# A change to a kernel

A Trainium2 kernel in raw Bass. Each change is traced through the code before it is run; then its result is given, and at the end why.

## The inputs

From the reference program:

~~~python
D_MODEL = 1024
BATCH = 1
SEQ = 512
DEPTH = 2
N_EVEN = (DEPTH + 1) // 2
N_ODD = DEPTH // 2
EPS = 1e-6
D_FF = 2816
N_MEM = 256
XA_HEADS = 4
XA_HEAD_DIM = D_MODEL // XA_HEADS
A_HEADS = 8
A_HEAD_DIM = 64
A_WIDTH = A_HEADS * A_HEAD_DIM
KV_RANK = 256
IDX_HEADS = 8
IDX_DIM = 64
TOPK_MAX = 256
Q_BLOCK = 128
B_WIDTH = D_MODEL - A_WIDTH
B_BLOCKS = 8
B_BLOCK_DIM = B_WIDTH // B_BLOCKS
CONV_W = 4
LRU_C = 8.0
EVEN_SPLITS = (A_WIDTH, KV_RANK, IDX_HEADS * IDX_DIM, IDX_DIM, IDX_HEADS, B_WIDTH, B_WIDTH)
EVEN_IN = sum(EVEN_SPLITS)
GLA_HEADS = 4
GLA_DK = D_MODEL // 2
GLA_DV = D_MODEL
GLA_DKH = GLA_DK // GLA_HEADS
GLA_DVH = GLA_DV // GLA_HEADS
GLA_GATE_RANK = 16
GLA_TAU = 16.0
GLA_CHUNK = 64
ODD_SPLITS = (GLA_DK, GLA_DK, GLA_DV, GLA_GATE_RANK, GLA_DV)
ODD_IN = sum(ODD_SPLITS)
N_FFN1_PRE, N_FFN1_POST, N_MIX_PRE, N_MIX_POST, N_XA_PRE, N_XA_POST, N_MEM_NORM, N_FFN2_PRE, N_FFN2_POST = range(9)
N_NORMS = 9
~~~

The reference program's inputs, by name, type and shape:

~~~text
x: float32 [1, 512, 1024]
mem: float32 [1, 256, 1024]
norms: float32 [2, 9, 1024]
ffn_w_gu: float32 [2, 2, 1024, 5632]
ffn_w_down: float32 [2, 2, 2816, 1024]
xa_w_q: float32 [2, 1024, 1024]
xa_w_kv: float32 [2, 1024, 2048]
xa_w_o: float32 [2, 1024, 1024]
ev_w_in: float32 [1, 1024, 2376]
ev_kv_norm: float32 [1, 256]
ev_w_uk: float32 [1, 256, 512]
ev_w_uv: float32 [1, 256, 512]
ev_conv_w: float32 [1, 4, 512]
ev_conv_b: float32 [1, 512]
ev_w_ra: float32 [1, 8, 64, 64]
ev_b_ra: float32 [1, 8, 64]
ev_w_ri: float32 [1, 8, 64, 64]
ev_b_ri: float32 [1, 8, 64]
ev_lam: float32 [1, 512]
ev_w_out: float32 [1, 1024, 1024]
od_w_in: float32 [1, 1024, 3088]
od_w_g2: float32 [1, 16, 512]
od_b_g: float32 [1, 512]
od_head_norm: float32 [1, 256]
od_w_out: float32 [1, 1024, 1024]
~~~

## The kernel

This version passes the check below. Parts that the changes do not touch are left out, as marked.

~~~python
import numpy as np
import concourse.bass as bass
from concourse import mybir
from contextlib import ExitStack
DM, SEQ, NMEM = 1024, 512, 256
DFF = 2816
P = 128
KT = DM // P
TT = SEQ // P
FT = DFF // P
MT = NMEM // P
EPS = 1e-6
UB = 8
UW = UB * P
# ... lines 15 to 19 left out
LRUT = 512 // P
CONV = 4
GH, GDK, GDV = 4, 128, 256
CH = 64
GR = 16
# ... lines 25 to 31 stand in the diff
UNITS = {
    "ffn": [("gate_up", 2 * FT), ("down", FT)],
    "even": [("q_idx", 4), ("kw_idx", 1), ("x_b", 4), ("c_kv", 2), ("q", 4), ("uk", 1), ("uv", 1), ("gate", 4),
             ("out", KT)],
    "cross": [("k", KT), ("v", KT), ("q", KT), ("out", KT)],
# ... lines 37 to 46 left out
    at, n = {}, 0
# ... lines 48 to 52 left out
def trunk(nc, parts, x, mem, wstream, cols, gains, post_gains, mem_gains, head_gain, w_ra, w_ri, w_g2, out):
    f32, f32r = mybir.dt.float32, mybir.dt.float32r
    ALU, ACT, AX = mybir.AluOpType, mybir.ActivationFunctionType, mybir.AxisListType
    U, _ = unit_starts(parts)
    NU = wstream.shape[0]
    NP = len(parts)
    ctx = ExitStack()
    with ctx:
        def sb(name, shape, dt=f32):
            return ctx.enter_context(nc.sbuf_tensor(name, shape, dt))
        def sem(name):
            return ctx.enter_context(nc.semaphore(name))
# ... lines 65 to 74 left out
        x_hi = sb("x_hi", [P, KT, SEQ], f32r)
        with ExitStack() as early:
            w_late_x = early.enter_context(nc.sbuf_tensor("w_late_x", [P, 2, UW], f32r))
        x_lo = sb("x_lo", [P, KT, SEQ], f32r)
# ... lines 79 to 83 left out
        with ExitStack() as own:
            def part_sb(name, shape, dt=f32):
                return own.enter_context(nc.sbuf_tensor(name, shape, dt))
            act_hi = part_sb("act_hi", [P, FT, SEQ], f32r)
            with ExitStack() as early:
                act_raw = early.enter_context(nc.sbuf_tensor("act_raw", [P, FT, SEQ], f32))
            act_lo = part_sb("act_lo", [P, FT, SEQ], f32r)
        with ExitStack() as own:
            def part_sb(name, shape, dt=f32):
                return own.enter_context(nc.sbuf_tensor(name, shape, dt))
            part_sb("act_first", [P, 2, SEQ])
            t_hi = part_sb("t_hi", [P, 4, KT // 2, SEQ // 2], f32r)
            t_lo = part_sb("t_lo", [P, 4, KT // 2, SEQ // 2], f32r)
            w_raw_odd = part_sb("w_raw_odd", [P, 2, UW])
        with ExitStack() as own:
            w_late = [own.enter_context(nc.sbuf_tensor(f"w_late{n}", [P, 2, UW], f32r)) for n in range(LATE)]
        with ExitStack() as own:
            def part_sb(name, shape, dt=f32):
                return own.enter_context(nc.sbuf_tensor(name, shape, dt))
# ... lines 103 to 124 left out
        with ExitStack() as own:
            def part_sb(name, shape, dt=f32):
                return own.enter_context(nc.sbuf_tensor(name, shape, dt))
# ... lines 128 to 151 left out
        with ExitStack() as own:
            def part_sb(name, shape, dt=f32):
                return own.enter_context(nc.sbuf_tensor(name, shape, dt))
# ... lines 155 to 170 left out
        ps = ctx.enter_context(nc.psum_tensor("ps", [P, 8, SEQ], f32))
        def bank(b):
            return ps[:, b, :]
# ... lines 174 to 176 left out
        w_free = sem("w_free")
# ... lines 178 to 191 left out
        x_hi_ready = sem("x_hi_ready")
        x_ready = sem("x_ready")
        stat_link = sem("stat_link")
        gu_free = sem("gu_free")
        silu_ready = sem("silu_ready")
        act_hi_ready = sem("act_hi_ready")
        xf_ready = sem("xf_ready")
        t_sum = sem("t_sum")
        t_hi_ready = sem("t_hi_ready")
        t_ready = sem("t_ready")
# ... lines 202 to 299 left out
        def weights(u, at=slice(None)):
            s = SLOT[u]
            if s >= SLOTS:
                place = w_late_x if s == SLOTS + LATE else (w_late_c if KIND[u] == "cross" else w_late)[s - SLOTS]
# ... lines 304 to 307 left out
        nffn = [sum(k == "ffn" for k, _, _ in parts[:i]) for i in range(NP)]
# ... lines 309 to 317 left out
        def proj_bank(i, t):
# ... lines 319 to 324 left out
            first = PT0[i, UNITS[parts[i][0]][0][0]]
            return bank(t - first if parts[i][0] in ("even", "gla") and t - first in (2, 3) else t % 2)
        def att_bank(i, w):
            return bank((PT0[i, "r"] + KT - 3 + w) % 2)
        def out_bank(i, hf, t):
            if parts[i][0] == "cross":
                return bank((6 - 4 * hf + t) % 8)
# ... lines 332 to 338 stand in the diff
        ATI = {"ffn": 0, "cross": XH * TT, "even": AH * TT, "gla": 0}
        ATO = {"ffn": 0, "cross": XH * 2, "even": 4, "gla": 0}
        A0 = [sum(ATI[k] for k, _, _ in parts[:i]) for i in range(NP)]
        O0 = [sum(ATO[k] for k, _, _ in parts[:i]) for i in range(NP)]
        def split_hi(act, v):
            act.wait_ge(w_in[RAW[v]], RAW_COUNT[v] * 16)
            if LAST_USE[v] is not None:
                act.wait_ge(w_free, LAST_USE[v] + 3)
            nc.scalar.activation(weights(v)[0], raw(v), ACT.Copy).then_inc(w_hi_ready, 1)
        def split_lo(dve, v):
            dve.wait_ge(w_hi_ready, v + 1)
            wh, wl = weights(v)
            nc.vector.tensor_tensor(wl, raw(v), wh.bitcast(f32), ALU.subtract).then_inc(w_ready, 1)
        HB = SEQ // 2
# ... lines 353 to 355 left out
        def moving(n):
            if n >= T1:
                return t_hi[:, n - T1, :, :], t_lo[:, n - T1, :, :]
            blocks = slice(0, KT // 2) if n == B11 else slice(KT // 2, KT)
            tokens = slice(HB, SEQ) if n == B22 else slice(0, HB)
            return x_hi[:, blocks, tokens], x_lo[:, blocks, tokens]
        def half_slots(i, first, n):
            s, c = (SLOT[U[i, "gate_up"]] + first // 2) % SLOTS, first % 2 * SEQ
            return w_hi[:, s, c:c + n * SEQ], w_lo[:, s, c:c + n * SEQ]
        def pair_raw(par):
            return (w_raw if par == 0 else w_raw_odd)[:, :, :].rearrange("p a b -> p (a b)")
        def sums(par):
# ... lines 368 to 378 stand in the diff
        g_both, u_second = tmp[:, 0, :], tmp[:, 1, 0:HB]
        K1, K2, K5, K3 = (tmp[:, 2 + n // 2, n % 2 * HB:(n % 2 + 1) * HB] for n in range(4))
        SEVENS = [nffn[i] * SEVEN - PLAIN for i in range(NP)]
        def three(dst, wh, wl, xh, xl, start, stop):
            nc.tensor.matmul(dst, wh, xh, start=start, stop=False)
            nc.tensor.matmul(dst, wh, xl, start=False, stop=False)
            return nc.tensor.matmul(dst, wl, xh, start=False, stop=stop)
        def unit_tile(pe, v, like, dst, xh, xl):
            pe.wait_ge(w_ready, v + 1)
            wh, wl = weights(like)
            for b in range(UB):
                at = slice(b * P, (b + 1) * P)
                last = three(dst, wh[:, at], wl[:, at], xh[:, b, :], xl[:, b, :], b == 0, b == UB - 1)
            last.then_inc(w_free, 1)
            return last
# ... lines 394 to 401 left out
        def stream_units():
            place = list(range(NU))
# ... lines 404 to 418 left out
        def _(sp):
# ... lines 420 to 425 left out
            for i, (kind, _, _) in enumerate(parts):
                for seg, k in UNITS[kind]:
                    for u in range(max(2, U[i, seg]), U[i, seg] + k):
                        if RAW[u] >= 2 and u < U[i, seg] + 2 * PLAIN + 4:
                            sp.wait_ge(w_free, U[i, seg] + 3)
# ... lines 431 to 442 left out
        def _(pool):
# ... lines 444 to 450 left out
            def even(i):
# ... lines 452 to 488 left out
                for v in range(U[i, "x_b"] + 3 + AHEAD, U[i, "q"] + 1 + AHEAD):
                    pool.wait_ge(w_hi_ready, v + 1)
                    pool.wait_ge(w_ready, v)
                    wh, wl = weights(v)
                    nc.gpsimd.tensor_tensor(wl, raw(v), wh.bitcast(f32), ALU.subtract).then_inc(w_ready, 1)
                    if v == U[i, "x_b"] + 3 + AHEAD:
                        fill(3)
                for c in range(LRUT):
                    T, R, Z = f_r[:, c, :], tmp[:, c, :], e_t[:, c % 2, :]
# ... lines 498 to 506 left out
                    nc.gpsimd.tensor_scalar(f_i[:, c, :], R, 2.0, -1.0, ALU.mult, ALU.add).then_inc(e["bv"], 1)
# ... lines 508 to 532 left out
        def _(act):
# ... lines 534 to 536 left out
            def post_square(i, hf, t):
# ... lines 538 to 540 left out
                else:
                    act.wait_ge(w_free, u0 + nu * (hf + 1) + 2)
# ... lines 543 to 561 left out
            def norm(i):
# ... lines 563 to 575 left out
                    nc.scalar.activation(stat[:, i, 16 + t:17 + t], stat[:, i, 12 + t:13 + t], ACT.Sqrt,
                                         bias=eps[:, 0:1]).then_inc(pre_root, 1)
                def upper(t):
                    for b in range(2):
                        act.wait_ge(xT_ready, 2 * TT * i + 2 * t + b + 1)
# ... lines 581 to 586 stand in the diff
                    nc.scalar.activation(c_kT[:, k, :], bank((PT0[i, "k"] + k) % 2)[:, 0:NMEM], ACT.Copy,
                                         scale=-(XD ** -0.5)).then_inc(p_free, 1)
                    split_hi(act, u + AHEAD)
                if parts[i][0] == "cross":
                    for t in range(TT):
                        post(i, t)
                    split_hi(act, U[i, "k"] + AHEAD - 1)
# ... lines 594 to 604 left out
                elif i == 0:
                    square(0)
                    square(1)
                    split_hi(act, 0)
                    upper(0)
                    upper(1)
                    split_hi(act, 1)
# ... lines 612 to 621 stand in the diff
                    post(i, 1)
# ... lines 623 to 635 stand in the diff
                    act.wait_ge(xs_ready, TT * (i + 1))
                    nc.scalar.dma_start(gain_bc[:, :], gains[i + 1:i + 2, :].to_broadcast([P, DM]))\
                        .then_inc(gain_in, 16)
                return upper
            def ffn(i):
                n0, u0, s0, d0 = nffn[i] * FT, U[i, "gate_up"], SEVENS[i], U[i, "down"]
                act.preload_act_table(ACT.Silu)
                def silu(j):
                    act.wait_ge(w_free, u0 + 2 * j + 4)
                    if j >= 2:
                        act.wait_ge(gu_free, n0 + j + 1)
# ... lines 647 to 660 stand in the diff
                        .then_inc(w_hi_ready, 1)
                def keep(it, par, place, src, n):
                    act.wait_ge(prod, pair_count(it, par, 5, 5 * s0 + (1, 2, 3, 4)[n]))
                    if n < 2:
                        act.wait_ge(g_sum, pair_count(it, par, 2, 2 * s0 + 1 + n))
                    else:
                        act.wait_ge(u_sum, pair_count(it, par, 1, s0 + 2))
                    nc.scalar.activation(place, bank(SETS[par][src])[:, 0:HB], ACT.Copy).then_inc(kept, 1)
# ... lines 669 to 671 left out
                def period(it, par):
                    nxt = (it + par, 1 - par)
                    keep(it, par, K1, 0, 0)
                    act.wait_ge(w_free, pair_count(it, par, 2, u0 + 3))
                    plain_upper(*nxt)
                    keep(it, par, K2, 0, 1)
                    keep(it, par, K5, 1, 2)
                    sum_upper(*nxt, 0)
                    keep(it, par, K3, 0, 3)
                    act.wait_ge(prod, pair_count(it, par, 5, 5 * s0 + 5))
                    sum_upper(*nxt, 1)
# ... lines 683 to 711 stand in the diff
                keep(it, par, K2, 0, 1)
                keep(it, par, K5, 1, 2)
# ... lines 714 to 720 stand in the diff
                act_upper(i, 1)
                split_hi(act, d0 + 3)
                output(i, "down", FT // 2)
            def act_upper(i, q):
                act.wait_ge(gu_free, nffn[i] * FT + 2 * q + 4)
                nc.scalar.activation(act_hi[:, 2 * q:2 * q + 2, :], act_raw[:, 2 * q:2 * q + 2, :], ACT.Copy)\
                    .then_inc(act_hi_ready, 1)
# ... lines 728 to 755 left out
            def output(i, seg, nu, ahead=0):
# ... lines 757 to 761 left out
                if parts[i][0] == "ffn":
                    act.wait_ge(gu_free, (nffn[i] + 1) * FT + 2)
# ... lines 764 to 777 left out
            def project(i, seg, n, dst, w=SEQ, func=ACT.Copy, at=0, first=0):
                u0, t0 = U[i, seg], PT0[i, seg]
                for j in range(first, n):
                    act.wait_ge(w_free, j + (u0 + 3))
# ... lines 782 to 786 left out
            def cross(i, upper):
                for hf in range(2):
# ... lines 789 to 793 left out
                    act.wait_ge(w_free, U[i, "v"] + 4 * hf + 6)
                    nc.scalar.activation(c_v_hi[:, :, hf * SEQ:(hf + 1) * SEQ], ps[:, 2 - 2 * hf:4 - 2 * hf, :],
                                         ACT.Copy).then_inc(v_hi, 1)
# ... lines 797 to 805 left out
                def query(j):
                    act.wait_ge(w_free, U[i, "q"] + j + 3)
                    nc.scalar.activation(c_q_hi[:, j % 4, :], proj_bank(i, PT0[i, "q"] + j), ACT.Copy).then_inc(q_hi, 1)
# ... lines 809 to 811 left out
                for m in range(N // 2 + 1):
# ... lines 813 to 828 left out
                    if 1 <= m < N // 2 + 1:
                        for step in (2 * m - 2, 2 * m - 1):
                            g, t = divmod(step, TT)
                            act.wait_ge(at_t, a0 + step + 1)
                            nc.scalar.activation(c_p_hi[:, g % 2, :, t * P:(t + 1) * P],
                                                 bank(2 + step % 2)[:, 0:MT * P].rearrange("p (k c) -> p k c", k=MT),
                                                 ACT.Copy).then_inc(at_pT, 1)
# ... lines 836 to 838 left out
            def outs(i, g):
                for o in range(2):
                    act.wait_ge(at_o, O0[i] + 2 * g + o + 1)
                    nc.scalar.activation(c_ohi[:, 2 * g + o, :], bank(4 + o), ACT.Copy).then_inc(at_ohi, 1)
            def even(i):
# ... lines 844 to 855 left out
                act.wait_ge(w_free, U[i, "kw_idx"] + 3)
# ... lines 857 to 859 left out
                nc.scalar.activation(e_k2[ID:2 * ID, :], bank(b)[0:ID, :], ACT.Copy).then_inc(p_free, 1)
                split_units(i, "kw_idx", 1)
                def project_one(seg, j, dst, at=0):
                    act.wait_ge(w_free, U[i, seg] + j + 3)
# ... lines 864 to 875 left out
                for k in range(2):
                    act.wait_ge(w_free, U[i, "c_kv"] + k + 3)
                    nc.scalar.activation(e_ck[:, k, :], proj_bank(i, PT0[i, "c_kv"] + k), ACT.Copy).then_inc(p_free, 1)
# ... lines 879 to 914 left out
                for k in range(2):
                    act.wait_ge(e["ckn"], k + 1)
                    nc.scalar.activation(e_ck_hi[:, k, :], e_ck[:, k, :], ACT.Copy).then_inc(e["ck_hi"], 1)
# ... lines 918 to 921 left out
                for n in range(4):
                    if n < 3:
                        act.wait_ge(e["uk_full"], n + 1)
                    else:
                        act.wait_ge(w_free, U[i, "uk"] + 3)
# ... lines 927 to 929 left out
                act.wait_ge(w_free, U[i, "uv"] + 3)
                nc.scalar.activation(e_v[:, :, :], ps[:, 2:6, :], ACT.Copy).then_inc(v_ready, 1)
                split_units(i, "uv", 1)
                a0, o0, N = A0[i], O0[i], AH * TT
                def upper_out(n):
                    half, j = divmod(n, 2)
                    act.wait_ge(at_o, o0 + n + 1)
                    nc.scalar.activation(x_hi[:, 2 * j:2 * j + 2, half * HT:(half + 1) * HT],
                                         bank(4 + n).rearrange("p (k c) -> p k c", k=2), ACT.Copy).then_inc(at_ohi, 1)
                for m in range(N // 2 + 1):
# ... lines 940 to 957 left out
                    if m >= 1:
                        for step in (2 * m - 2, 2 * m - 1):
                            g, t = even_step(step)
                            act.wait_ge(at_t, a0 + step + 1)
                            nc.scalar.activation(e_pT[:, g % 2, 0:t + 1, t * P:(t + 1) * P],
                                                 bank(2 + step % 2)[:, 0:(t + 1) * P]
                                                 .rearrange("p (k c) -> p k c", k=t + 1), ACT.Copy).then_inc(at_pT, 1)
# ... lines 965 to 982 left out
                    if m in (12, 14):
                        for c in (m - 12, m - 11):
                            act.wait_ge(e["y"], c + 1)
                            nc.scalar.activation(x_hi[:, 4 + c, :], e_xc[:, c, :], ACT.Copy).then_inc(e["y_hi"], 1)
# ... lines 987 to 989 left out
            def gla(i):
# ... lines 991 to 993 left out
                act.wait_ge(w_free, U[i, "g_lr"] + 3)
                nc.scalar.activation(g_lr[:, :], bank(PT0[i, "g_lr"] % 2)[0:GR, :], ACT.Copy).then_inc(p_free, 1)
# ... lines 996 to 1025 left out
                act.wait_ge(w_free, U[i, "v"] + 6)
                nc.scalar.activation(g_v[:, :, 0:SEQ], ps[:, 4:8, :], ACT.Copy).then_inc(v_ready, 1)
                split_units(i, "v", 3, GH)
                act.wait_ge(w_free, U[i, "v"] + 10)
                nc.scalar.activation(g_v[:, :, SEQ:2 * SEQ], ps[:, 0:4, :], ACT.Copy).then_inc(v_ready, 1)
# ... lines 1031 to 1072 left out
        def _(dve):
            dve.sem_inc(gu_free, 2)
# ... lines 1075 to 1088 left out
            def post(i, t):
                inv, ms, root = stat[:, i, 8 + t:9 + t], stat[:, i, 28 + t:29 + t], stat[:, i, 4 + t:5 + t]
                if feeds_selection(i):
                    dve.wait_ge(o_sq, TT * (2 * i - 1) + t + 1)
                    nc.vector.tensor_tensor(ms, stat[:, i, 24 + t:25 + t], ms, ALU.add).then_inc(full_ssq, 1)
# ... lines 1094 to 1103 left out
            def update(i, t, at=slice(None)):
                nc.vector.scalar_tensor_tensor(h[:, t, at], f[:, t, at], stat[:, i, 8 + t:9 + t], h[:, t, at],
                                               ALU.mult, ALU.add).then_inc(h_ready, 1)
            def norm(i):
# ... lines 1108 to 1126 left out
                def lower(t):
                    for b in range(2):
                        dve.wait_ge(x_hi_ready, 2 * TT * i + 2 * t + b + 1)
                        xh = x_hi[:, 4 * b:4 * b + 4, t * P:(t + 1) * P]
                        nc.vector.tensor_tensor(x_lo[:, 4 * b:4 * b + 4, t * P:(t + 1) * P],
                                                turn_bank(i, t, b).rearrange("p (k c) -> p k c", k=4),
                                                xh.bitcast(f32), ALU.subtract).then_inc(x_ready, 1)
# ... lines 1134 to 1193 left out
            def last_update():
                for t in range(TT - 1):
                    post(NP, t)
                    update(NP, t)
                post(NP, TT - 1)
                update(NP, TT - 1, slice(0, SEQ))
# ... lines 1200 to 1235 stand in the diff
                def plain_lower(it, par):
                    dve.wait_ge(w_hi_ready, pair_count(it, par, 2, u0 + 1))
# ... lines 1238 to 1247 stand in the diff
                    wh, wl = half_slots(i, 6, 1)
                    nc.vector.tensor_tensor(wl, pair_raw(par)[:, SEQ:UW], wh.bitcast(f32), ALU.subtract)\
                        .then_inc(w_ready, 1)
                def gate_first(it, par):
                    dve.wait_ge(kept, pair_count(it, par, 4, 4 * s0 + 1))
                    dve.wait_ge(w_free, pair_count(it, par, 2, u0 + 3))
                    nc.vector.tensor_tensor(g_both[:, 0:HB], bank(SETS[par][2])[:, 0:HB], K1, ALU.add).then_inc(g_sum, 1)
                def gate_second(it, par):
                    dve.wait_ge(prod, pair_count(it, par, 5, 5 * s0 + 5))
                    nc.vector.tensor_tensor(g_both[:, HB:SEQ], bank(SETS[par][1])[:, 0:HB], K2, ALU.add)\
                        .then_inc(g_sum, 1)
                def up_second(it, par):
                    dve.wait_ge(kept, pair_count(it, par, 4, 4 * s0 + 4))
                    nc.vector.tensor_tensor(u_second, K3, K5, ALU.add).then_inc(u_sum, 1)
                def pair_mul(it, par):
                    dve.wait_ge(silu_ready, pair_count(it, par, 1, n0 + 1))
# ... lines 1264 to 1269 left out
                    dve.wait_ge(w_free, pair_count(it, par, 2, u0 + 4))
                    b = SETS[par][0]
                    nc.vector.tensor_tensor(tile[:, :, 0:HB], ps[:, b:b + 1, 0:HB], tmp[:, 0:1, 0:HB], ALU.mult)\
                        .then_inc(gu_free, 1)
                def period(it, par, front):
                    nxt = (it + par, 1 - par)
                    front()
                    first_sums(*nxt)
                    second_sum(*nxt)
                    gate_first(it, par)
                    third_sum(*nxt)
                    plain_lower(*nxt)
                    sum_lower(*nxt, 0)
                    up_second(it, par)
# ... lines 1284 to 1315 stand in the diff
                gate_first(it, 0)
                third_sum(it, 1)
                plain_lower(it, 1)
                sum_lower(it, 1, 0)
                up_second(it, 0)
                gate_second(it, 0)
                sum_lower(it, 1, 1)
                last_lower(it, 1)
                with dve.Fori(PLAIN // 2, FT // 2 - 1) as it:
                    period(it, 1, lambda: pair_mul(it, 0))
# ... lines 1326 to 1337 stand in the diff
                act_lower(i, 1)
                split_lo(dve, d0 + 3)
                output(i, "down", FT // 2)
            def act_lower(i, q):
                dve.wait_ge(act_hi_ready, nffn[i] * (FT // 2) + q + 1)
                nc.vector.tensor_tensor(act_lo[:, 2 * q:2 * q + 2, :], act_raw[:, 2 * q:2 * q + 2, :],
                                        act_hi[:, 2 * q:2 * q + 2, :].bitcast(f32), ALU.subtract).then_inc(act_ready, 1)
            def mem_norm(i):
# ... lines 1346 to 1348 left out
                link(nc.vector.tensor_scalar(inv, c_stat[:, 0:MT], 1.0 / DM, EPS, ALU.mult, ALU.add))
# ... lines 1350 to 1355 left out
            def mem_lower(i):
                c = ncross[i + 1]
                for m in range(MT):
                    for b in range(2):
                        dve.wait_ge(memT_hi, 4 * c + 2 * m + b + 1)
                        nc.vector.tensor_tensor(c_mem_lo[:, 4 * b:4 * b + 4, m * P:(m + 1) * P],
                                                bank(4 + 2 * m + b).rearrange("p (k c) -> p k c", k=4),
                                                c_mem_hi[:, 4 * b:4 * b + 4, m * P:(m + 1) * P].bitcast(f32),
                                                ALU.subtract).then_inc(memT_used, 1)
# ... lines 1365 to 1390 left out
            def cross(i, lower):
                c = ncross[i]
                def key_lo(n):
                    dve.wait_ge(k_hi, 2 * c + n + 1)
                    at = slice(4 * n, 4 * n + 4)
                    nc.vector.tensor_tensor(c_k_lo[:, at, :], c_kT[:, at, :], c_k_hi[:, at, :].bitcast(f32),
                                            ALU.subtract).then_inc(k_lo, 1)
                def value_lo(hf):
                    dve.wait_ge(v_hi, 2 * c + hf + 1)
                    at = slice(hf * SEQ, (hf + 1) * SEQ)
                    nc.vector.tensor_tensor(c_v_lo[:, :, at], ps[:, 2 - 2 * hf:4 - 2 * hf, :],
                                            c_v_hi[:, :, at].bitcast(f32), ALU.subtract).then_inc(v_ready, 1)
# ... lines 1403 to 1414 left out
                def query(j):
                    dve.wait_ge(q_hi, KT * c + j + 1)
                    nc.vector.tensor_tensor(c_q_lo[:, j % 4, :], proj_bank(i, PT0[i, "q"] + j),
                                            c_q_hi[:, j % 4, :].bitcast(f32), ALU.subtract).then_inc(p_free, 1)
                    split_lo(dve, U[i, "q"] + j + AHEAD)
                def outs(g):
                    for o in range(2):
                        dve.wait_ge(at_ohi, O0[i] + 2 * g + o + 1)
                        nc.vector.tensor_tensor(c_olo[:, 2 * g + o, :], bank(4 + o),
                                                c_ohi[:, 2 * g + o, :].bitcast(f32), ALU.subtract).then_inc(at_olo, 1)
# ... lines 1425 to 1459 left out
            def even(i):
# ... lines 1461 to 1495 left out
                for n in range((TT - 1) * IH):
# ... lines 1497 to 1499 left out
                    wh, score = e_w[:, b + 1, hd:hd + 1], bank(index_bank[n % 6])[:, 0:w]
# ... lines 1501 to 1503 left out
                    else:
                        dve.wait_ge(e["acc"], n)
                        nc.vector.scalar_tensor_tensor(e_sc[:, b, 0:w], score, wh, e_sc[:, b, 0:w], ALU.mult, ALU.add).then_inc(e["acc"], 1)
# ... lines 1507 to 1526 left out
                for k in range(2):
                    dve.wait_ge(e["ck_hi"], k + 1)
                    nc.vector.tensor_tensor(e_ck_lo[:, k, :], e_ck[:, k, :], e_ck_hi[:, k, :].bitcast(f32),
                                            ALU.subtract).then_inc(e["ck_ready"], 1)
# ... lines 1531 to 1540 left out
                def lower_out(n):
# ... lines 1542 to 1544 left out
                    nc.vector.tensor_tensor(x_lo[:, 2 * j:2 * j + 2, at],
                                            bank(4 + n).rearrange("p (k c) -> p k c", k=2),
                                            x_hi[:, 2 * j:2 * j + 2, at].bitcast(f32), ALU.subtract).then_inc(at_olo, 1)
# ... lines 1548 to 1555 left out
                def lower_y(c):
                    dve.wait_ge(e["y_hi"], c + 1)
                    nc.vector.tensor_tensor(x_lo[:, 4 + c, :], e_xc[:, c, :], x_hi[:, 4 + c, :].bitcast(f32),
                                            ALU.subtract).then_inc(e["y_ready"], 1)
                dve.wait_ge(e["tri"], 1)
                sums = e_st[:, 0:16].rearrange("p (s k) -> p s k", k=4)
                for m in range(N // 2 + 1):
# ... lines 1563 to 1574 left out
                    if m < N // 2:
                        for step in (2 * m, 2 * m + 1):
# ... lines 1577 to 1581 left out
                            nc.vector.tensor_tensor_reduce(
                                out=e_p[:, step % 6, 0:w], in0=bank(step % 2)[:, 0:w],
                                in1=e_tri[:, :] if t == 0 else e_sc[:, t - 1, 0:w], scale=1.0, scalar=MASKED,
                                op0=ALU.add, op1=ALU.min, accum_out=e_st[:, c:c + 1]).then_inc(at_sm, 1)
# ... lines 1586 to 1607 left out
            def gla(i):
# ... lines 1609 to 1643 left out
                for w in range(TT * GH):
# ... lines 1645 to 1651 left out
                    for a in range(2):
# ... lines 1653 to 1661 left out
                        link(ins) if a == 0 and c != SEQ // CH - 2 else ins.then_inc(gs["S"], 1)
# ... lines 1663 to 1701 left out
            def gated_lower(T):
                for b in range(2):
                    dve.wait_ge(gs["y_hi"], 2 * T + b + 1)
                    y = tmp[:, 2 * (T % 2) + b, :].rearrange("p (k c) -> p k c", k=4)
                    nc.vector.tensor_tensor(x_lo[:, 4 * b:4 * b + 4, T * P:(T + 1) * P], y,
                                            x_hi[:, 4 * b:4 * b + 4, T * P:(T + 1) * P].bitcast(f32),
                                            ALU.subtract).then_inc(gs["y_ready"], 1)
            for i in range(NP):
                lower = norm(i)
                if parts[i][0] == "ffn":
                    ffn(i)
# ... lines 1713 to 1720 left out
        def _(pe):
            pe.sem_inc(w_free, 2)
            pe.wait_ge(consts, 5)
            def turn_x(i, t):
# ... lines 1725 to 1730 stand in the diff
                    for k in range(4):
                        last = nc.tensor.transpose(turn_bank(i, t, b)[:, k * P:(k + 1) * P],
                                                   f[:, t, (4 * b + k) * P:(4 * b + k + 1) * P], ident[:, :])
                    last.then_inc(xT_ready, 1)
# ... lines 1735 to 1737 left out
            def norm(i, banks):
                u0, h0 = U[i, UNITS[parts[i][0]][0][0]], SEQ // 2
                def half_unit(q, hf):
                    u = u0 + q
                    wh, wl = weights(u)
                    tokens = slice(hf * h0, (hf + 1) * h0)
# ... lines 1744 to 1749 stand in the diff
                            pe.wait_ge(f_ready, TT * (2 * i - 1) + banks[q] - first + 1)
                    for b in range(UB):
                        if q == 0 and b % 4 == 0:
                            pe.wait_ge(x_ready, 2 * TT * i + TT * (hf + 1) - (1 if b == 0 else 0))
                        at = slice(b * P, (b + 1) * P)
                        last = three(bank(banks[q])[:, tokens], wh[:, at], wl[:, at],
                                     x_hi[:, b, tokens], x_lo[:, b, tokens], b == 0, b == UB - 1)
# ... lines 1757 to 1772 left out
                half_unit(3, 0)
                for q in range(4):
                    half_unit(q, 1).then_inc(w_free, 1)
            def ffn(i):
# ... lines 1777 to 1786 stand in the diff
                    for b in range(KT // 2):
                        at = slice(b * P, (b + 1) * P)
                        first, final = start and b == 0, b == KT // 2 - 1
                        nc.tensor.matmul(dst, wh[:, at], xh[:, b, :], start=first, stop=False, skip_group_check=True)
                        nc.tensor.matmul(dst, wh[:, at], xl[:, b, :], start=False, stop=False, skip_group_check=True)
                        last = nc.tensor.matmul(dst, wl[:, at], xh[:, b, :], start=False, stop=final,
                                                skip_group_check=True)
                    return last
                def seven(it, par):
                    s0 = SEVENS[i]
                    a, b, c = (bank(n)[:, 0:HB] for n in SETS[par])
                    pe.wait_ge(gu_free, pair_count(it, par, 1, n0 + 1))
                    pe.wait_ge(w_ready, pair_count(it, par, 2, u0 + 1))
                    product(0, a, True).then_inc(prod, 1)
# ... lines 1801 to 1819 stand in the diff
                output(i, "down", FT // 2, act_hi, act_lo)
            def output(i, seg, nu, src_hi, src_lo, halves=(0, 1), tile_ready=None):
                u0, n0 = U[i, seg], nffn[i] * FT
                mem_next = i + 1 < NP and parts[i + 1][0] == "cross"
                def blocks(hf, q, t):
                    wh, wl = weights(u0 + hf * nu + q)
                    for j in range(2):
                        at = slice(j * SEQ, (j + 1) * SEQ)
                        ah, al = (a[:, 2 * q + j, t * P:(t + 1) * P] for a in (src_hi, src_lo))
                        last = streamed(out_bank(i, hf, t), ah, al, wh[:, at], wl[:, at],
                                        q + j == 0, q == nu - 1 and j == 1)
                    return last
                for hf in halves:
                    late = late_units(i) if hf else 0
                    if parts[i][0] == "ffn":
                        pe.wait_ge(gu_free, hf + n0 + FT + 1)
                    by_tile = 2 if tile_ready is not None and hf == 0 else 0
                    if by_tile:
                        pe.wait_ge(w_ready, u0 + by_tile)
                        for t in range(TT):
                            tile_ready(t)
                            for q in range(by_tile):
                                last = blocks(hf, q, t)
                                if t == TT - 1:
                                    last.then_inc(w_free, 1)
                    for q in range(by_tile, nu - late):
                        if parts[i][0] == "ffn":
                            pe.wait_ge(act_ready, nffn[i] * (FT // 2) + q + 1)
# ... lines 1848 to 1852 left out
                        last.then_inc(w_free, 1)
                        if q == 1 and mem_next and hf == 1:
                            mem_turn(i)
                    if late:
                        pe.wait_ge(w_ready, u0 + (hf + 1) * nu)
                        for t in range(TT):
                            for q in range(nu - late, nu):
                                last = blocks(hf, q, t)
                                if t == TT - 1:
                                    last.then_inc(w_free, 1)
# ... lines 1863 to 1879 left out
            def values(i, seg, group, units, off, xh, xl, tiles, b0):
                for q in range(units):
                    v = U[i, seg] + off + q
                    pe.wait_ge(w_ready, v + 1)
                    for j in range(2):
                        wh, wl = weights(v, slice(j * SEQ, (j + 1) * SEQ))
                        k = 2 * q + j
                        for t in range(tiles):
                            ah, al = (a[:, k, t * P:(t + 1) * P] for a in (xh, xl))
                            dst = bank(b0 + t)
                            first, final = k == 0, k == 2 * units - 1
                            last = streamed(dst, ah, al, wh, wl, first, final)
                    last.then_inc(w_free, 1)
# ... lines 1893 to 1902 left out
            def cross(i):
# ... lines 1904 to 1915 left out
                pe.wait_ge(x_ready, 2 * TT * (i + 1))
                a0, q0, u0, nu = A0[i], PT0[i, "q"], U[i, "out"], KT // 2
                N = XH * TT
                def query(n):
                    j, half = divmod(n, 2)
                    u = U[i, "q"] + j
                    wh, wl = weights(u)
# ... lines 1923 to 1929 left out
                    if half == 1:
                        last.then_inc(w_free, 1)
                def out_blocks(q, t):
                    wh, wl = weights(u0 + q)
# ... lines 1934 to 1955 left out
                def pieces(*which):
                    for q, t in which:
# ... lines 1958 to 1960 left out
                        if t == TT - 1:
                            last.then_inc(w_free, 1)
# ... lines 1963 to 2009 left out
            def even(i):
# ... lines 2011 to 2014 left out
                def blocks(seg, first, n):
                    for q in range(first, first + n):
# ... lines 2017 to 2021 left out
                        wh, wl = weights(u)
# ... lines 2023 to 2025 left out
                        if b == UB - 1:
                            last.then_inc(w_free, 1)
# ... lines 2028 to 2076 left out
                wh, wl = weights(u)
# ... lines 2078 to 2118 left out
                def out_tile(q, t):
# ... lines 2120 to 2124 left out
                    wh, wl = weights(u0 + q)
# ... lines 2126 to 2310 left out
~~~

## The check

Each version is built for the chip and then run in the instruction-level simulator with its race detector on. The run must end, and the outputs must be finite and agree with the reference within bounds. A version can fail by a data race, a semaphore race, a deadlock, NaN or inf, wrong values, a read of memory that it has not written, or a refusal by the build. The simulator fills memory that was never written with NaN and refuses most reads of bytes that still belong to an earlier tile.

## Change 1, to the kernel above

~~~diff
--- before.py
+++ after.py
@@ -25,7 +25,7 @@
 SLOTS = 4
 LATE = 3
 AHEAD = 4
-PLAIN = 4
+PLAIN = 2
 SEVEN = FT - PLAIN
 PARTS = [("ffn", 0, 0), ("even", 0, 0), ("cross", 0, 0), ("ffn", 0, 1),
          ("ffn", 1, 0), ("gla", 1, 0), ("cross", 1, 0), ("ffn", 1, 1)]
@@ -332,7 +332,7 @@
             return bank(4 * (1 - hf) + t)
         def turn_bank(i, t, b):
             if i > 0 and parts[i - 1][0] == "cross":
-                return bank((6, 0, 6, 4)[t] + b)
+                return bank((6, 2, 6, 4)[t] + b)
             return bank(4 + 2 * (t % 2) + b)
         VG = {"ffn": 0, "cross": 2, "even": 1, "gla": 2}
         V0 = [sum(VG[k] for k, _, _ in parts[:i]) for i in range(NP)]
@@ -368,11 +368,15 @@
             return f[:, 2 * par:2 * par + 2, :].rearrange("p a b -> p (a b)")
         def pair_count(it, par, per, base):
             return it * (2 * per) + (per * par + base)
-        xf = f[:, :, :].rearrange("p a b -> p (a b)").rearrange("p (k c) -> p k c", c=SEQ)
         def xf_part(k, t):
-            return xf[:, k * KT // 2:(k + 1) * KT // 2, t * HB:(t + 1) * HB]
+            return f[:, 2 * t:2 * t + 2, k * SEQ:(k + 1) * SEQ]
         def xf_block(n):
             return xf_part(*((0, 0), (0, 1), (1, 1), (1, 0))[n])
+        def by_tile(place, n):
+            return place[:, n, :, :].rearrange("p k (t c) -> p t k c", c=P)
+        def xf_tiles(n):
+            return xf_block(n).rearrange("p t (k c) -> p t k c", c=P)
+        first_place = act_raw[:, FT - 4:FT, :].rearrange("p a b -> p (a b)")
         def pair_in(i, it, par, n):
             u = U[i, "gate_up"] + 2 * PLAIN + 2 * par + n
             return it * 16 + (RAW_COUNT[u] - PLAIN // 2) * 16
@@ -581,6 +585,11 @@
                         nc.scalar.activation(x_hi[:, 4 * b:4 * b + 4, t * P:(t + 1) * P],
                                              turn_bank(i, t, b).rearrange("p (k c) -> p k c", k=4),
                                              ACT.Copy).then_inc(x_hi_ready, 1)
+                def whole(t):
+                    if parts[i][0] == "ffn":
+                        for b in range(2):
+                            nc.scalar.activation(f[:, t, b * SEQ:(b + 1) * SEQ], turn_bank(i, t, b), ACT.Copy)\
+                                .then_inc(xf_ready, 1)
                 def key(k):
                     u = U[i, "k"] + k
                     act.wait_ge(w_free, u + 3)
@@ -612,10 +621,14 @@
                     nc.scalar.activation(gain_bc[:, :], gain_ps, ACT.Copy).then_inc(gain_in, 16)
                     square(2)
                     square(3)
+                    whole(0)
                     split_hi(act, 2)
                     upper(2)
                     split_hi(act, 3)
+                    whole(1)
                     upper(3)
+                    whole(2)
+                    whole(3)
                 else:
                     post(i, 0)
                     square(0)
@@ -623,13 +636,17 @@
                     square(1)
                     upper(0)
                     post_square(i - 1, 1, 2)
+                    whole(0)
                     upper(1)
                     post_mean(i, 2)
                     post(i, 3)
+                    whole(1)
                     square(2)
                     square(3)
                     upper(2)
+                    whole(2)
                     upper(3)
+                    whole(3)
                 if i == 0:
                     act.wait_ge(cols_in, 16)
                 if i + 1 < NP:
@@ -647,14 +664,15 @@
                     nc.scalar.activation(tmp[:, j % 2, :], bank(2 * (j % 2)), ACT.Silu).then_inc(silu_ready, 1)
                 def t_upper(n):
                     act.wait_ge(t_sum, 4 * nffn[i] + n + 1)
-                    nc.scalar.activation(t_hi[:, n, :, :], xf_block(n), ACT.Copy).then_inc(t_hi_ready, 1)
+                    nc.scalar.activation(by_tile(t_hi, n), xf_tiles(n), ACT.Copy).then_inc(t_hi_ready, 1)
                 def plain_upper(it, par):
                     act.wait_ge(w_in[2 * par + 1], pair_in(i, it, par, 0))
                     nc.scalar.activation(half_slots(i, 0, 2)[0], pair_raw(par)[:, UW:2 * UW], ACT.Copy)\
                         .then_inc(w_hi_ready, 1)
-                def sum_upper(it, par, n):
+                def sum_upper(it, par, n, place=None):
+                    S = sums(par) if place is None else place
                     act.wait_ge(s_sum, pair_count(it, par, 3, 3 * s0 + 2 + n))
-                    nc.scalar.activation(half_slots(i, 2 + 2 * n, 2)[0], sums(par)[:, n * UW:(n + 1) * UW], ACT.Copy)\
+                    nc.scalar.activation(half_slots(i, 2 + 2 * n, 2)[0], S[:, n * UW:(n + 1) * UW], ACT.Copy)\
                         .then_inc(s_hi_ready, 1)
                 def last_upper(par):
                     nc.scalar.activation(half_slots(i, 6, 1)[0], pair_raw(par)[:, SEQ:UW], ACT.Copy)\
@@ -683,29 +701,27 @@
                     pair_silu(it, par)
                     act.wait_ge(w_free, pair_count(it, par, 2, u0 + 4))
                     last_upper(1 - par)
-                split_hi(act, u0 + 4)
+                first = (PLAIN // 2, 0)
+                t_upper(0)
+                act.wait_ge(w_free, u0 + 3)
+                plain_upper(*first)
+                t_upper(1)
                 silu(0)
-                split_hi(act, u0 + 5)
+                t_upper(2)
+                t_upper(3)
+                act.wait_ge(w_free, u0 + 4)
+                sum_upper(*first, 0, first_place)
+                act.wait_ge(w_free, u0 + 5)
+                sum_upper(*first, 1, first_place)
                 silu(1)
-                split_hi(act, u0 + 6)
-                for n in range(3):
-                    t_upper(n)
-                split_hi(act, u0 + 7)
-                t_upper(3)
-                act.wait_ge(w_free, u0 + 4 + 3)
-                plain_upper(PLAIN // 2, 0)
-                silu(2)
-                act.wait_ge(w_free, u0 + 5 + 3)
-                sum_upper(PLAIN // 2, 0, 0)
-                act.wait_ge(w_free, u0 + 6 + 3)
-                sum_upper(PLAIN // 2, 0, 1)
-                silu(3)
+                act.wait_ge(w_free, u0 + 6)
                 last_upper(0)
                 with act.Fori(PLAIN // 2, FT // 2 - 1) as it:
                     period(it, 0)
                     period(it, 1)
                 period(FT // 2 - 1, 0)
                 it, par = FT // 2 - 1, 1
+                act_upper(i, 0)
                 keep(it, par, K1, 0, 0)
                 act.wait_ge(w_free, u0 + 2 * FT - 2 + 3)
                 split_hi(act, d0)
@@ -714,7 +730,6 @@
                 split_hi(act, d0 + 1)
                 keep(it, par, K3, 0, 3)
                 act.wait_ge(prod, 5 * (s0 + FT))
-                act_upper(i, 0)
                 split_hi(act, d0 + 2)
                 pair_silu(it, par)
                 act.wait_ge(w_free, d0 + 2)
@@ -1200,36 +1215,32 @@
                 update(NP, TT - 1, slice(SEQ, 2 * SEQ))
             def ffn(i):
                 n0, u0, s0, d0 = nffn[i] * FT, U[i, "gate_up"], SEVENS[i], U[i, "down"]
-                def whole(n):
-                    at = slice(2 * n, 2 * n + 2)
-                    nc.vector.tensor_tensor(xf[:, at, :], x_hi[:, at, :].bitcast(f32), x_lo[:, at, :].bitcast(f32),
-                                            ALU.add).then_inc(xf_ready, 1)
                 def t_form(n, a, op, b):
-                    dve.wait_ge(t_sum, 4 * nffn[i] + n) if n else dve.wait_ge(xf_ready, 4 * (nffn[i] + 1))
+                    dve.wait_ge(t_sum, 4 * nffn[i] + n) if n else dve.wait_ge(xf_ready, 2 * TT * (nffn[i] + 1))
                     nc.vector.tensor_tensor(xf_block(n), a, b, op).then_inc(t_sum, 1)
                 def t_lower(n):
                     dve.wait_ge(t_hi_ready, 4 * nffn[i] + n + 1)
-                    nc.vector.tensor_tensor(t_lo[:, n, :, :], xf_block(n), t_hi[:, n, :, :].bitcast(f32), ALU.subtract)\
+                    nc.vector.tensor_tensor(by_tile(t_lo, n), xf_tiles(n), by_tile(t_hi, n).bitcast(f32), ALU.subtract)\
                         .then_inc(t_ready, 1)
                 def mul(j):
                     dve.wait_ge(silu_ready, n0 + j + 1)
                     nc.vector.tensor_tensor(act_raw[:, j, :], bank(2 * (j % 2) + 1), tmp[:, j % 2, :], ALU.mult)\
                         .then_inc(gu_free, 1)
-                def first_sums(it, par):
-                    R, S = pair_raw(par), sums(par)
+                def first_sums(it, par, place=None):
+                    R, S = pair_raw(par), sums(par) if place is None else place
                     for n in range(2):
                         dve.wait_ge(w_in[2 * par + 1 - n], pair_in(i, it, par, n))
                     nc.vector.tensor_tensor(S[:, SEQ:3 * SEQ].rearrange("p (a b) -> p a b", a=2),
                                             R[:, 0:SEQ].rearrange("p (a b) -> p a b", a=1).to_broadcast([P, 2, SEQ]),
                                             R[:, SEQ:3 * SEQ].rearrange("p (a b) -> p a b", a=2), ALU.subtract)\
                         .then_inc(s_sum, 1)
-                def second_sum(it, par):
-                    R, S = pair_raw(par), sums(par)
+                def second_sum(it, par, place=None):
+                    R, S = pair_raw(par), sums(par) if place is None else place
                     dve.wait_ge(s_sum, pair_count(it, par, 3, 3 * s0 + 1))
                     nc.vector.tensor_tensor(S[:, 0:SEQ], R[:, UW:UW + SEQ], S[:, SEQ:2 * SEQ], ALU.subtract)\
                         .then_inc(s_sum, 1)
-                def third_sum(it, par):
-                    R, S = pair_raw(par), sums(par)
+                def third_sum(it, par, place=None):
+                    R, S = pair_raw(par), sums(par) if place is None else place
                     dve.wait_ge(s_sum, pair_count(it, par, 3, 3 * s0 + 2))
                     nc.vector.tensor_tensor(S[:, 3 * SEQ:4 * SEQ], R[:, UW + SEQ:2 * UW], S[:, 0:SEQ], ALU.subtract)\
                         .then_inc(s_sum, 1)
@@ -1238,10 +1249,11 @@
                     wh, wl = half_slots(i, 0, 2)
                     nc.vector.tensor_tensor(wl, pair_raw(par)[:, UW:2 * UW], wh.bitcast(f32), ALU.subtract)\
                         .then_inc(w_ready, 1)
-                def sum_lower(it, par, n):
+                def sum_lower(it, par, n, place=None):
+                    S = sums(par) if place is None else place
                     dve.wait_ge(s_hi_ready, pair_count(it, par, 2, 2 * s0 + 1 + n))
                     wh, wl = half_slots(i, 2 + 2 * n, 2)
-                    nc.vector.tensor_tensor(wl, sums(par)[:, n * UW:(n + 1) * UW], wh.bitcast(f32), ALU.subtract)\
+                    nc.vector.tensor_tensor(wl, S[:, n * UW:(n + 1) * UW], wh.bitcast(f32), ALU.subtract)\
                         .then_inc(s_ready, 1)
                 def last_lower(it, par):
                     dve.wait_ge(w_hi_ready, pair_count(it, par, 2, u0 + 2))
@@ -1284,32 +1296,24 @@
                     gate_second(it, par)
                     sum_lower(*nxt, 1)
                     last_lower(*nxt)
-                dve.wait_ge(x_ready, 2 * TT * (i + 1))
-                for n in range(4):
-                    whole(n)
-                split_lo(dve, u0 + 4)
-                mul(0)
+                first = (PLAIN // 2, 0)
+                first_sums(*first, first_place)
+                second_sum(*first, first_place)
+                third_sum(*first, first_place)
                 t_form(0, xf_part(0, 1), ALU.subtract, xf_part(0, 0))
                 t_form(1, xf_part(1, 1), ALU.add, xf_part(0, 1))
                 t_form(2, xf_part(1, 1), ALU.add, xf_part(0, 0))
-                split_lo(dve, u0 + 5)
                 t_form(3, xf_part(1, 0), ALU.subtract, xf_part(1, 1))
+                plain_lower(*first)
+                mul(0)
+                t_lower(2)
+                t_lower(0)
+                sum_lower(*first, 0, first_place)
+                t_lower(1)
+                sum_lower(*first, 1, first_place)
+                t_lower(3)
+                last_lower(*first)
                 mul(1)
-                split_lo(dve, u0 + 6)
-                for n in range(3):
-                    t_lower(n)
-                split_lo(dve, u0 + 7)
-                t_lower(3)
-                first = (PLAIN // 2, 0)
-                first_sums(*first)
-                second_sum(*first)
-                third_sum(*first)
-                plain_lower(*first)
-                mul(2)
-                sum_lower(*first, 0)
-                sum_lower(*first, 1)
-                mul(3)
-                last_lower(*first)
                 it, par = first
                 first_sums(it, 1)
                 second_sum(it, 1)
@@ -1326,12 +1330,12 @@
                     period(it + 1, 0, lambda: pair_mul(it, 1))
                 it = FT // 2 - 1
                 pair_mul(it, 0)
+                act_lower(i, 0)
                 split_lo(dve, d0)
                 dve.wait_ge(gu_free, n0 + FT + 1)
                 gate_first(it, 1)
                 split_lo(dve, d0 + 1)
                 up_second(it, 1)
-                act_lower(i, 0)
                 gate_second(it, 1)
                 split_lo(dve, d0 + 2)
                 pair_mul(it, 1)
@@ -1725,6 +1729,8 @@
                 pe.wait_ge(xs_ready, TT * i + t + 1)
                 if t >= 2:
                     pe.wait_ge(x_ready, 2 * TT * i + 2 * (t - 2) + 2)
+                    if parts[i][0] == "ffn":
+                        pe.wait_ge(xf_ready, 2 * TT * nffn[i] + 2 * (t - 2) + 2)
                 if t == 3 and i > 0:
                     pe.wait_ge(f_ready, TT * 2 * i)
                 for b in range(2):
@@ -1744,6 +1750,8 @@
                     pe.wait_ge(w_ready, u + 1)
                     if hf == 0 and i == 0 and banks[q] == 2:
                         pe.wait_ge(gain_in, 16)
+                    if hf == 0 and parts[i][0] == "ffn" and banks[q] == 2:
+                        pe.wait_ge(xf_ready, 2 * TT * nffn[i] + 4)
                     if hf == 0 and i > 0:
                         first = 2 if parts[i - 1][0] == "cross" else 0
                         if banks[q] >= first:
@@ -1777,10 +1785,6 @@
                 n0, u0 = nffn[i] * FT, U[i, "gate_up"]
                 pe.wait_ge(gu_free, n0 + 2)
                 norm(i, (0, 1, 2, 3))
-                def pair(j):
-                    pe.wait_ge(gu_free, n0 + j + 1)
-                    unit_tile(pe, u0 + 2 * j, u0 + 2 * j, bank(2 * (j % 2)), x_hi, x_lo)
-                    unit_tile(pe, u0 + 2 * j + 1, u0 + 2 * j + 1, bank(2 * (j % 2) + 1), x_hi, x_lo)
                 def product(n, dst, start):
                     wh, wl = half_slots(i, n, 1)
                     xh, xl = moving(MOVING[n])
@@ -1801,19 +1805,25 @@
                     product(1, c, True).then_inc(w_free, 1)
                     pe.wait_ge(s_ready, pair_count(it, par, 2, 2 * s0 + 1))
                     pe.wait_ge(kept, pair_count(it, par, 4, 4 * s0 + 1))
+                    if par == 0:
+                        pe.wait_ge(t_ready, 4 * nffn[i] + 1)
                     product(2, a, False).then_inc(prod, 1)
+                    if par == 0:
+                        pe.wait_ge(t_ready, 4 * nffn[i] + 2)
                     product(3, b, True).then_inc(prod, 1)
                     pe.wait_ge(s_ready, pair_count(it, par, 2, 2 * s0 + 2))
                     pe.wait_ge(kept, pair_count(it, par, 4, 4 * s0 + 2))
+                    if par == 0:
+                        pe.wait_ge(t_ready, 4 * nffn[i] + 3)
                     product(4, a, False).then_inc(prod, 1)
                     pe.wait_ge(kept, pair_count(it, par, 4, 4 * s0 + 3))
                     product(5, b, False).then_inc(prod, 1)
                     pe.wait_ge(w_ready, pair_count(it, par, 2, u0 + 2))
                     pe.wait_ge(kept, pair_count(it, par, 4, 4 * s0 + 4))
+                    if par == 0:
+                        pe.wait_ge(t_ready, 4 * nffn[i] + 4)
                     product(6, a, False).then_inc(w_free, 1)
-                for j in range(2, PLAIN):
-                    pair(j)
-                pe.wait_ge(t_ready, 4 * (nffn[i] + 1))
+                pe.wait_ge(xf_ready, 2 * TT * (nffn[i] + 1))
                 with pe.Fori(PLAIN // 2, FT // 2) as it:
                     seven(it, 0)
                     seven(it, 1)
~~~

### Trace

1. Hunks in order.
 - `PLAIN` 4 → 2: `SEVEN` = 20; counts and loop bounds move.
 - `turn_bank` after cross: tile 1 moves from banks 0,1 to 2,3.
 - `xf_part` now addresses `f[:, 2t:2t+2, k*SEQ:(k+1)*SEQ]`; new `by_tile`, `xf_tiles`, `first_place` = `act_raw` rows 18..21.
 - ACT `whole(t)` copies turn banks into `f`, adding to `xf_ready`.
 - ACT prologue: `split_hi` of units 4..7 and `silu(2)`, `silu(3)` removed; `act_upper(i, 0)` earlier.
 - DVE: old `whole` gone, sums take `place`, `t_lower` order 2,0,1,3, `act_lower(i, 0)` earlier.
 - PE: `xf_ready` waits in `turn_x`, `half_unit` and `ffn`, `t_ready` waits in `seven`, `pair` removed.

2. Counts with `PLAIN` 2. Pairs 0 and 1 are the norm's four units. The loops run `it` 1..10, so pairs 2..21, twenty of them. `SEVENS` = 20n-2. At it=1, par=0: `prod` base 10+5(20n-2) = 100n; `s_sum` 6+3(20n-2)+1 = 60n+1; `s_ready` 40n+1; `kept` 80n+1; all are the first increment of the part. `w_ready` wait is 4+u0+1 = u0+5: four norm units, then `plain_lower`. `w_free` after the norm is u0+6, and `product(1...)` makes u0+7 = 4+u0+3. Last pair: `prod` at it=10 is 100+5+5(20n-2)+5 = 100n+100, equal to `5 * (s0 + FT)` = 5(20n-2+22). The counts agree.

3. Raw input. `pair_in` at it=1 is 16+(RAW_COUNT-1)*16, the full count of unit u0+4. The SP bound `2 * PLAIN + 4` is u0+8, covering u0+6 and u0+7, the first odd pair, held by `w_free` U+3. The tables that set `RAW` and `SLOT` are left out.

4. Weight slots. `half_slots` puts products 0,1 in the slot of unit 0, 2,3 in unit 1's, 4,5 in unit 2's, 6 in unit 3's. The ACT prologue waits u0+3 before `plain_upper`, u0+4 and u0+5 before the two `sum_upper`, and u0+6 before `last_upper`. Each is exactly the `w_free` value after units 0, 1, 2, 3.

5. Does `whole(t)` overwrite `f[:, t]` before PE has transposed it? `whole(0)` follows `upper(0)`, `whole(1)` follows `upper(1)`, and the same for 2 and 3. `upper` waits `xT_ready` on both halves of the tile, attached to the last transposes.

6. Can PE overwrite a turn bank that `whole` still reads? Normally tiles 0,2 share 4,5 and 1,3 share 6,7; after cross tiles 0,2 share 6,7. `turn_x` waits `2 * (t - 2) + 2` of `xf_ready`: both halves of tile t-2. After cross, tile 1 sits in 2,3, which the norm then fills; `half_unit` for bank 2 waits `xf_ready` +4, and bank 3 comes later in the printed end of the order, with `x_ready` +4 covering the DVE reader. The pair loop waits for all eight.

7. Are banks 2,3 free when tile 1 is turned? Cross output uses (6-4hf+t)%8: half 1 puts tiles 0,1 in banks 2,3. `turn_x(1)` waits `xs_ready` for tile 1, which needs the updated residual of that tile and so its drained output. The draining lines are left out, but the data dependence is plain.

8. ACT `whole` and DVE `lower` may both read one turn bank. Neither writes, so no value depends on the order. The Trainium skill's PSUM page does say that ScalarE and VectorE reads of one bank and quadrant collide on hardware. Whether the detector reports two reads is not printed. `post_square` appears to wait only on PE's `w_free` in its else branch, which suggests such parallel readers already exist; its body is left out. A residual risk.

9. Could `xf_ready` +4 deadlock? For i=0, `whole(1)` follows `upper(2)`, which needs `turn_x(2)`. PE must turn tile 2 before `half_unit(2, 0)`. That order is in left-out lines 1757 to 1772. `turn_x(2)` itself needs `whole(0)`, which follows `upper(0)`, `upper(1)` and `square(3)`. For i>0 `whole(1)` precedes `upper(2)`, so no cycle there. No printed line makes a cycle.

10. Layout. A turn bank is four 128-column blocks of one token tile, so `f[:, t, b*512...]` is (k c). A part is [P,2,512]; `xf_tiles` gives [P,2,4,128]. `t_hi[:, n]` is [P,4,256], and `by_tile` gives [P,2,4,128] in the same index order. That is three free dims per operand, which the `s3s3d3_tt` form holds. Blocks k=0,1 and tokens t=0,1 match `moving`.

11. In-place forms: each block is written once, each `t_form` waits for the previous count. `t_upper(n)` waits n+1, and block n is not altered by a later form. `sums(1)` overwrites `f[:, 2:4]` only after all four `t_lower` on DVE, each of which waited for `t_hi_ready`.

12. `t_ready` counts assume `t_lower` order 2,0,1,3 matches products 2,3,4,6. `MOVING` is left out. The weights tell: product 2 uses S[0:512], the second-level sum, paired with the second-level form 2; product 3 uses S[512:1024], the first-level sum it was built from, with form 0; product 4 the other first-level sum, with form 1; product 6 the last form, built from form 2. Product 5 uses the third sum and an untouched block. The order fits the Winograd scheme, and the par 1 product follows all four.

13. `first_place`: 4*512 = 2048 elements, the size of `sums`. It is region rows 40..43; `t_hi` holds 2..9, `t_lo` 10..17, `w_raw_odd` 18..21. Former part: the removed `x_ready` wait was on DVE's own increments; `lower` in `norm` waits `x_hi_ready`, hence PE's turns, the last of which follow the former part's output in PE order. Where `norm` calls `lower` is unprinted. Rows 18..21 are next written by pair 9, long after `sum_lower(..., 1, first_place)`.

14. Removed `x_ready` on DVE also guarded x reads that no longer exist. PE's norm keeps its own `x_ready` waits up to +8.

15. Banks and tmp. `seven(1, 0)` waits `gu_free` n0+3: `mul(0)` done; `seven(1, 1)` waits n0+4: `mul(1)`. `gate_first` writes `tmp` 0 after `mul(0)`, and `up_second` writes `tmp` 1 after `mul(1)`.

16. Prologue cycle test. ACT waits DVE for `t_sum` and `s_sum`, both issued first on DVE. DVE waits ACT in order: `plain_upper`, `silu(0)`, `t_upper(2)`, `sum_upper`, `t_upper(3)`, `last_upper`, `silu(1)`. Besides these ACT needs norm `w_free` values and the `w_in` wait of `plain_upper` there. It drains.

17. `act_upper(i, 0)` writes `act_hi` rows 0,1, the unused `act_first`, so live T data is spared. Its `gu_free` n0+4 is long met; `act_lower` follows by `act_hi_ready`.

18. No fault stands in the printed lines. The riskiest new access is `whole` reading the turn banks and overwriting `f`; `pe.wait_ge(xf_ready, 2 * TT * nffn[i] + 2 * (t - 2) + 2)` and the bank 2 wait close the banks, `upper`'s `xT_ready` closes `f`. The open points are the PE order of step 9 and the parallel reads of step 8. The forecast is a pass.

Verdict before the run: it passes the check (chance of passing: 82 in 100).

### Result

The version failed with a data race.

~~~text
PsumBankConflict: PSUM bank conflict (core 0): Activation READ(ps) and the earlier DVE READ(ps) both use PSUM bank 4, partitions 0-31, and nothing orders them: the earlier instruction is DVE instruction #10 and engine Activation is only synchronized with DVE instructions through #8.
Prior Instruction I-4065 : DVE TensorTensor wait:S[x_hi_ready]>=1 out=[dt.float32r@x_lo_set:[[4096, 128], [512, 4], [1, 128]]] in=[dt.float32@ps_set+2048:[[4096, 128], [1, 512]], dt.float32@x_hi_set:[[4096, 128], [512, 4], [1, 128]]] op=AluOpType.subtract  update:S[x_ready]++1
Current Instruction I-1068 : ACT Activation out=[dt.float32@f_set:[[4096, 128], [1, 512]]] in=[dt.float32@ps_set+2048:[[4096, 128], [1, 512]], 0, 1, 0] func=ActivationFunctionType.Copy  update:S[xf_ready]++1
~~~

## Trying a fix

Step 8 found it. I-1068 is ACT's `whole(0)`, `b` = 0, whose `xf_ready` copy reads bank 4; I-4065, DVE #10, is `lower(0)` reading that bank after `x_hi_ready` 1. ACT is synchronized only through #8. Copying before `upper`'s increment lets DVE's existing wait order all eight half-tile reads.

~~~diff
--- before.py
+++ after.py
@@ -583,12 +583,10 @@
                     for b in range(2):
                         act.wait_ge(xT_ready, 2 * TT * i + 2 * t + b + 1)
+                        if parts[i][0] == "ffn":
+                            nc.scalar.activation(f[:, t, b * SEQ:(b + 1) * SEQ], turn_bank(i, t, b), ACT.Copy)\
+                                .then_inc(xf_ready, 1)
                         nc.scalar.activation(x_hi[:, 4 * b:4 * b + 4, t * P:(t + 1) * P],
                                              turn_bank(i, t, b).rearrange("p (k c) -> p k c", k=4),
                                              ACT.Copy).then_inc(x_hi_ready, 1)
-                def whole(t):
-                    if parts[i][0] == "ffn":
-                        for b in range(2):
-                            nc.scalar.activation(f[:, t, b * SEQ:(b + 1) * SEQ], turn_bank(i, t, b), ACT.Copy)\
-                                .then_inc(xf_ready, 1)
                 def key(k):
                     u = U[i, "k"] + k
@@ -622,12 +620,8 @@
                     square(2)
                     square(3)
-                    whole(0)
                     split_hi(act, 2)
                     upper(2)
                     split_hi(act, 3)
-                    whole(1)
                     upper(3)
-                    whole(2)
-                    whole(3)
                 else:
                     post(i, 0)
@@ -637,15 +631,11 @@
                     upper(0)
                     post_square(i - 1, 1, 2)
-                    whole(0)
                     upper(1)
                     post_mean(i, 2)
                     post(i, 3)
-                    whole(1)
                     square(2)
                     square(3)
                     upper(2)
-                    whole(2)
                     upper(3)
-                    whole(3)
                 if i == 0:
                     act.wait_ge(cols_in, 16)
~~~

Each copy into `f` now follows the transposes of its own half and precedes the `x_hi_ready` increment that `lower` awaits, so the bank reads are ordered. No wait is added, and `xf_ready` keeps its totals and order, so no new cycle arises. The risks are an unprinted ACT use of `f` between the old and new places, and a later fault in the new prologue that this stop hid. A pass is the likelier outcome. Chance of passing: 70 in 100.

The patched version failed with a data race.

~~~text
RaceCondition: Single-core race (core 0)
WRITE(f) without proper synchronization with prior op READ(f) which is DVE instruction #41, but this WRITE is only synchronized with DVE instructions through #35.
Prior Instruction I-4131 : DVE TensorTensor wait:S[t_hi_ready]>=2 out=[dt.float32r@t_lo_set+1024:[[4096, 128], [128, 2], [256, 4], [1, 128]]] in=[dt.float32@f_set+2048:[[4096, 128], [1024, 2], [1, 512]], dt.float32@t_hi_set+1024:[[4096, 128], [128, 2], [256, 4], [1, 128]]] op=AluOpType.subtract  update:S[t_ready]++1
Current Instruction I-4142 : DVE TensorTensor wait:S[w_in2]>=16 out=[dt.float32@f_set+2560:[[4096, 128], [1, 1024]]] in=[dt.float32@w_raw_odd_set:[[2048, 128], [0, 2], [1, 512]], dt.float32@w_raw_odd_set+512:[[2048, 128], [1, 1024]]] op=AluOpType.subtract  update:S[s_sum]++1
~~~

### A second try, on top of the first

The bank conflict is gone; a second fault behind it now shows. I-4131, DVE #41, is `t_lower(1)`: `xf_block(1)` is `f[:, 2:4, 0:512]`, offset 2048 with two runs of 512 at step 1024. I-4142 is `first_sums(it, 1)`, writing `sums(1)[:, SEQ:3 * SEQ]`, offsets 2560 to 3583. They share 3072 to 3583. Both run on DVE, but the write is synchronized only through #35, and its `w_in2` wait adds nothing about DVE. Step 11 relied on program order. The change moved `t_lower` behind the first pair's sums, which used to stand between. The write needs a wait on `t_ready` for the part's fourth increment, `4 * (nffn[i] + 1)`, which also covers `t_lower(2)`, the other reader in `f[:, 2:4]`. Later sums follow their own `s_sum` waits.

~~~diff
--- before.py
+++ after.py
@@ -1306,4 +1306,5 @@
                 mul(1)
                 it, par = first
+                dve.wait_ge(t_ready, 4 * (nffn[i] + 1))
                 first_sums(it, 1)
                 second_sum(it, 1)
~~~

All four `t_lower` calls stand before the wait and each increments `t_ready` once, so the count is reached and no cycle arises. Their reads of `f` are then complete before `sums(1)` is written. `second_sum(it, 1)` waits for a still later DVE increment, which covers `mul(1)` before `up_second` reuses `tmp`. What remains is a further fault in the rearranged pair loop or in a later part, where `first_place` covers a former part's bytes. Chance of passing: 73 in 100.

The patched version passed the check.

The runs confirm both orderings as the check sees them; the patched version was not run on a chip. The patch cures both faults. It makes ACT's `upper`, and so DVE's `lower`, follow the full copy of each half. The wait is one count beyond what the reported write needs: "needs a wait on `t_ready` for the part's fourth increment" is wrong, since `t_lower(1)` is third in issue order. The fourth guards reads in `f[:, 0:2]` only.

## Why change 1 failed

Two engines that both use one PSUM bank on the same partitions must be ordered, even when both only read: the first message states it. Before the change `upper` then `lower` were ordered through `x_hi_ready`, and the old `whole` read `x_hi` and `x_lo` in SBUF.

A chip is exposed too. The Trainium skill's PSUM page measures a ScalarE read with a VectorE read on one bank and quadrant as raising `PSUM_COLLISION`, status 1004, and mostly giving the colliding readers wrong data. That needs the reads to overlap in time; this kernel was not run on a chip.

The second rule comes from the second message: issue order on DVE does not order a write after an earlier DVE read of the same bytes. A wait or an explicit drain must show that the reader has completed. A wait on the increment of a later DVE compute instruction serves too, as `second_sum` shows. Before the change the first pair's sums, with their own `s_sum` waits, stood between the `t_lower` calls and `first_sums(it, 1)`.

The trace in hindsight. Step 8 failed. It found the pair of readers, then said "Neither writes, so no value depends on the order", which the PSUM page it cites contradicts. It also leaned on the left-out body of `post_square` to suppose that parallel readers already existed, and reduced a certain lack of order to "a residual risk". The printed code was enough: `whole` had no wait on DVE, and `lower` increments `x_ready` only with its bank read. Step 18 then closed the banks against PE alone.

Step 11 failed as well. It let the place of the `t_lower` calls "on DVE" protect their reads of `f[:, 2:4]`, and the waits on `t_hi_ready` that it names show only that ACT has read, not that `t_lower` has. The second run reported this race, which the first had hidden, and the patched version passes with the `t_ready` wait. The printed order showed it: only `sum_lower(*first, 1, first_place)`, `t_lower(3)`, `last_lower` and `mul(1)` stand between `t_lower(1)` and `first_sums(it, 1)`, and none of their waits shows that `t_lower(1)` has completed.

Step 13 has a harmless slip: `mul(j)` writes `act_raw[:, j, :]`, so by the pair numbers of step 2 rows 18..21 belong to pairs 18..21, from `it` = 9 on, and not to pair 9.

To carry over. When a change adds a reader of a PSUM bank on ScalarE or VectorE, list the other engines' accesses to that bank in the same partition quadrants, TensorE's included, and find the semaphore or barrier that orders each pair. Reads against reads count as conflicts. When it moves instructions on ScalarE, VectorE or GpSimd, find the wait or explicit drain that covers each reuse of bytes; issue order is not enough.
